# Semaphore waits of the rolled loops reworked so that none has a threshold of zero on the first trip (attention, GLA and MLP phases of a hand-synchronised block kernel)

A Trainium2 kernel in raw Bass, reviewed for correctness before it was run.

## The reference

~~~python
import jax, jax.numpy as jnp
from jax import lax
import numpy as np
D_MODEL = 2048
BATCH = 1
SEQ = 512
DEPTH = 1
CHUNK = 64
Q_BLOCK = 128
D_MIX = D_MODEL
FOX_WIDTH = D_MIX // 2
GLA_WIDTH = D_MIX - FOX_WIDTH
FOX_HEAD_DIM = 128
FOX_HEADS = FOX_WIDTH // FOX_HEAD_DIM
GLA_HEADS = 4
GLA_DV = GLA_WIDTH // GLA_HEADS
GLA_DK = GLA_DV // 2
GLA_KEY_WIDTH = GLA_HEADS * GLA_DK
GLA_GATE_RANK = 16
GLA_GATE_TEMP = 16.0
D_FF = 4 * D_MODEL
N_MOD = 6
EPS = 1e-6
IN_SIZES = (FOX_WIDTH, FOX_WIDTH, FOX_WIDTH, FOX_HEADS,
            GLA_KEY_WIDTH, GLA_KEY_WIDTH, GLA_WIDTH, GLA_GATE_RANK, GLA_WIDTH)
IN_OFFSETS = tuple(int(o) for o in np.cumsum(IN_SIZES)[:-1])
D_IN_PROJ = int(sum(IN_SIZES))
kernel_name = "hymba_fox_gla_sandwich_adaln_block"
def rmsnorm(x, g):
    xf = x.astype(jnp.float32)
    y = xf * lax.rsqrt(jnp.mean(xf * xf, axis=-1, keepdims=True) + EPS)
    return (y * g.astype(jnp.float32)).astype(x.dtype)
def head_rmsnorm(x, g):
    xf = x.astype(jnp.float32)
    y = xf * lax.rsqrt(jnp.mean(xf * xf, axis=-1, keepdims=True) + EPS)
    return (y * g.astype(jnp.float32)).astype(x.dtype)
def forgetting_attention(q, k, v, log_f):
    s = q.shape[1]
    scale = FOX_HEAD_DIM ** -0.5
    cum = jnp.transpose(jnp.cumsum(log_f, axis=1), (0, 2, 1))
    neg = jnp.finfo(jnp.float32).min
    outs = []
    for i in range(s // Q_BLOCK):
        q0, q1 = i * Q_BLOCK, (i + 1) * Q_BLOCK
        qb, kb, vb = q[:, q0:q1], k[:, :q1], v[:, :q1]
        logits = jnp.einsum('bqhd,bkhd->bhqk', qb, kb,
                            preferred_element_type=jnp.float32) * scale
        bias = cum[:, :, q0:q1, None] - cum[:, :, None, :q1]
        q_pos = jnp.arange(q0, q1)[:, None]
        k_pos = jnp.arange(q1)[None, :]
        logits = jnp.where(q_pos >= k_pos, logits + bias, neg)
        p = jax.nn.softmax(logits, axis=-1)
        outs.append(jnp.einsum('bhqk,bkhd->bqhd', p.astype(vb.dtype), vb))
    return jnp.concatenate(outs, axis=1)
def gla_chunk_causal(q, k, v, log_a):
    b, s, h, dk = q.shape
    dv = v.shape[-1]
    nc = s // CHUNK
    qc = q.reshape(b, nc, CHUNK, h, dk).astype(jnp.float32) * (dk ** -0.5)
    kc = k.reshape(b, nc, CHUNK, h, dk).astype(jnp.float32)
    vc = v.reshape(b, nc, CHUNK, h, dv).astype(jnp.float32)
    la = log_a.reshape(b, nc, CHUNK, h, dk)
    cum = jnp.cumsum(la, axis=2)
    total = cum[:, :, -1]
    k_dec = kc * jnp.exp(total[:, :, None] - cum)
    u = jnp.einsum('bnchk,bnchv->nbhkv', k_dec, vc)
    decay = jnp.transpose(jnp.exp(total), (1, 0, 2, 3))
    def step(state, inp):
        d_n, u_n = inp
        state = d_n[..., None] * state + u_n
        return state, state
    init = jnp.zeros((b, h, dk, dv), jnp.float32)
    _, states = lax.scan(step, init, (decay, u))
    o = jnp.einsum('bnchk,nbhkv->bnchv', qc, states)
    return o.reshape(b, s, h, dv).astype(v.dtype)
def token_mixer(h, w_in, b_fgate, w_gla_a2, b_gla_a2, g_fox_out, g_gla_out, w_out):
    b, s, _ = h.shape
    proj = h @ w_in
    fq, fk, fv, ff, gq, gk, gv, ga, gr = jnp.split(proj, IN_OFFSETS, axis=-1)
    log_f = jax.nn.log_sigmoid((ff + b_fgate).astype(jnp.float32))
    fox = forgetting_attention(fq.reshape(b, s, FOX_HEADS, FOX_HEAD_DIM),
                               fk.reshape(b, s, FOX_HEADS, FOX_HEAD_DIM),
                               fv.reshape(b, s, FOX_HEADS, FOX_HEAD_DIM), log_f)
    fox = head_rmsnorm(fox, g_fox_out).reshape(b, s, FOX_WIDTH)
    log_a = jax.nn.log_sigmoid((ga @ w_gla_a2 + b_gla_a2).astype(jnp.float32)) / GLA_GATE_TEMP
    gla = gla_chunk_causal(gq.reshape(b, s, GLA_HEADS, GLA_DK),
                           gk.reshape(b, s, GLA_HEADS, GLA_DK),
                           gv.reshape(b, s, GLA_HEADS, GLA_DV),
                           log_a.reshape(b, s, GLA_HEADS, GLA_DK))
    gla = head_rmsnorm(gla, g_gla_out).reshape(b, s, GLA_WIDTH) * jax.nn.silu(gr)
    return jnp.concatenate([fox, gla], axis=-1) @ w_out
def squared_relu_mlp(h, w_mlp_in, w_mlp_out):
    return jnp.square(jax.nn.relu(h @ w_mlp_in)) @ w_mlp_out
def setup_inputs(seed: int = 0) -> dict:
    key = jax.random.key(seed)
    ks = jax.random.split(key, 20)
    nrm = lambda k, shape, s: jax.random.normal(k, shape, jnp.float32) * s
    gain = lambda k, shape: 1.0 + nrm(k, shape, 0.02)
    L = DEPTH
    return {
        "x": nrm(ks[0], (BATCH, SEQ, D_MODEL), 1.0),
        "c": nrm(ks[1], (BATCH, D_MODEL), 1.0),
        "w_ada": nrm(ks[2], (L, D_MODEL, N_MOD * D_MODEL), 0.5 * D_MODEL ** -0.5),
        "b_ada": nrm(ks[3], (L, N_MOD * D_MODEL), 0.02),
        "g_pre_mix": gain(ks[4], (L, D_MODEL)),
        "g_post_mix": gain(ks[5], (L, D_MODEL)),
        "w_in": nrm(ks[6], (L, D_MODEL, D_IN_PROJ), D_MODEL ** -0.5),
        "b_fgate": 2.0 + nrm(ks[7], (L, FOX_HEADS), 0.1),
        "w_gla_a2": nrm(ks[8], (L, GLA_GATE_RANK, GLA_KEY_WIDTH), GLA_GATE_RANK ** -0.5),
        "b_gla_a2": nrm(ks[9], (L, GLA_KEY_WIDTH), 0.02),
        "g_fox_out": gain(ks[10], (L, FOX_HEADS, FOX_HEAD_DIM)),
        "g_gla_out": gain(ks[11], (L, GLA_HEADS, GLA_DV)),
        "w_out": nrm(ks[12], (L, D_MIX, D_MODEL), D_MIX ** -0.5),
        "g_pre_mlp": gain(ks[13], (L, D_MODEL)),
        "g_post_mlp": gain(ks[14], (L, D_MODEL)),
        "w_mlp_in": nrm(ks[15], (L, D_MODEL, D_FF), D_MODEL ** -0.5),
        "w_mlp_out": nrm(ks[16], (L, D_FF, D_MODEL), D_FF ** -0.5),
    }
def reference(x, c, w_ada, b_ada, g_pre_mix, g_post_mix, w_in, b_fgate, w_gla_a2,
              b_gla_a2, g_fox_out, g_gla_out, w_out, g_pre_mlp, g_post_mlp,
              w_mlp_in, w_mlp_out):
    c_act = jax.nn.silu(c)
    for i in range(DEPTH):
        mod = (c_act @ w_ada[i] + b_ada[i])[:, None, :]
        shift_m, scale_m, gate_m, shift_f, scale_f, gate_f = jnp.split(mod, N_MOD, axis=-1)
        h = rmsnorm(x, g_pre_mix[i]) * (1.0 + scale_m) + shift_m
        y = token_mixer(h, w_in[i], b_fgate[i], w_gla_a2[i], b_gla_a2[i],
                        g_fox_out[i], g_gla_out[i], w_out[i])
        x = x + gate_m * rmsnorm(y, g_post_mix[i])
        h = rmsnorm(x, g_pre_mlp[i]) * (1.0 + scale_f) + shift_f
        y = squared_relu_mlp(h, w_mlp_in[i], w_mlp_out[i])
        x = x + gate_f * rmsnorm(y, g_post_mlp[i])
    return x
_drawn_inputs = setup_inputs
def setup_inputs(seed=0):
    import zlib
    import numpy as np
    out = dict(_drawn_inputs(seed))
    spreads = {}
    factors = {'g_pre_mix': 6.624,
     'g_post_mix': 21.421,
     'b_fgate': 6.149,
     'b_gla_a2': 8.0,
     'g_fox_out': 200.0,
     'g_gla_out': 70.855,
     'g_pre_mlp': 84.828,
     'g_post_mlp': 106.097}
    for name, (base, spread) in spreads.items():
        noise = np.random.default_rng([zlib.crc32(name.encode()), seed]).standard_normal(out[name].shape)
        drawn = base * np.exp(spread * noise) if base else spread * noise
        out[name] = __import__('jax').numpy.asarray(drawn.astype(out[name].dtype))
    for name, factor in factors.items():
        out[name] = (out[name] * factor).astype(out[name].dtype)
    return out
~~~

## The kernel before

This version passed the check below.

Parts that the change does not touch are left out, as marked.

~~~python
from contextlib import ExitStack
import numpy as np
import concourse.bass as bass
from concourse import mybir
F32 = mybir.dt.float32
F32R = mybir.dt.float32r
ALU = mybir.AluOpType
ACT = mybir.ActivationFunctionType
AX_X = mybir.AxisListType.X
P = 128
KIB = 1024
def build_block(nc, x, c, w_ada, b_ada, g_pre_mix, g_post_mix, w_in, b_fgate, w_gla_a2, b_gla_a2,
                g_fox_out, g_gla_out, w_out, g_pre_mlp, g_post_mlp, w_mlp_in, w_mlp_out, out):
    _, SEQ, D = x.shape
    KT = D // P
    TB = SEQ // P
    FOX_HEADS, FOX_DIM = g_fox_out.shape[1:]
    GLA_HEADS, GLA_DV = g_gla_out.shape[1:]
    RANK, GLA_KEYS = w_gla_a2.shape[1:]
    GLA_DK = GLA_KEYS // GLA_HEADS
    FOX_WIDTH = FOX_HEADS * FOX_DIM
    GLA_WIDTH = GLA_HEADS * GLA_DV
    D_FF = w_mlp_in.shape[2]
    CHUNK = 64
    NCH = SEQ // CHUNK
    EPS = 1e-6
    GATE_TEMP = 16.0
    MASKED = float(np.finfo(np.float32).min)
    assert FOX_DIM == P and GLA_DK == P and GLA_DV == 2 * P and SEQ == 512 and KT == 16
    FF_COL = 3 * FOX_WIDTH
    GQ_COL = FF_COL + FOX_HEADS
    GK_COL = GQ_COL + GLA_KEYS
    GV_COL = GK_COL + GLA_KEYS
    GA_COL = GV_COL + GLA_WIDTH
    GR_COL = GA_COL + RANK
    TILES = 6
    FOX_GROUPS = FOX_HEADS // 2
    GROUPS = FOX_GROUPS + GLA_HEADS
    QA, QB, KA, KB, VA, VB = range(6)
    GQ, GK, GV0, GV1, GR0, GR1 = range(6)
    MM_G = KT // 2
    MM_O = KT // 4
    CG = D // 512
    FBLK = 1024
    FT = FBLK // P
    FBS = D_FF // FBLK
    M_OUT = GROUPS * MM_G
    M_MLP = M_OUT + CG * MM_O
    MM_F = 2 * MM_O + CG * 2
    FOX_DMAS, GLA_DMAS = 2, 4
    RAW_GLA = 16 * FOX_DMAS * (FOX_GROUPS * MM_G // 2)
    RAW_OUT = RAW_GLA + 16 * GLA_DMAS * (GLA_HEADS * MM_G // 2)
    RAW_MLP = RAW_OUT + 16 * (CG * MM_O // 2)
    SHIFT_M, SCALE_M, GATE_M, SHIFT_F, SCALE_F, GATE_F = [n * D for n in range(6)]
    Q_F = KT
    Q_GM = 2 * KT
    Q_GF = Q_GM + KT // 2
# ... lines 58 to 64 left out
    with ExitStack() as ctx:
        base = 16512
        R_A = base
        R_B = R_A + 64 * KIB
        R_C = R_B + 32 * KIB
        R_G = R_C + 48 * KIB
        R_T = R_G + 12 * KIB
        R_AD = R_G + 32 * KIB
        R_GG = R_AD + 16 * KIB
        R_K = R_GG + 8 * KIB
# ... lines 75 to 84 left out
        x_res = at("x_res", [P, TB, D], R_B)
        hid_hi = at("hid_hi", [P, FT, SEQ], R_B, F32R)
        hid_lo = at("hid_lo", [P, FT, SEQ], R_B + 16 * KIB, F32R)
        hid_tmp = at("hid_tmp", [P, FT, SEQ], R_B + 16 * KIB)
        w_raw = [at(f"w_raw{s}", [P, 2048], R_C + 8 * KIB * s) for s in range(2)]
        w_hi = [at(f"w_hi{s}", [P, 2048], R_C + 8 * KIB * (2 + s), F32R) for s in range(2)]
# ... lines 91 to 156 left out
        bank = [ctx.enter_context(nc.psum_tensor(f"bank{b}", [P, 512], F32)) for b in range(8)]
        BA, BB = bank[6], bank[7]
        cum_dram = nc.dram_tensor("cum_scratch", (FOX_HEADS, SEQ), F32, kind="Internal").ap()
        x1_dram = nc.dram_tensor("x1_scratch", (SEQ, D), F32, kind="Internal").ap()
        x1_t = x1_dram.rearrange("(t p) d -> p t d", p=P)
        def sem(name):
            return ctx.enter_context(nc.semaphore(name))
# ... lines 164 to 180 left out
        tile_sum = sem("tile_sum")
        ev_act = sem("ev_act")
        ev_dve = sem("ev_dve")
        consts = sem("consts")
# ... lines 185 to 210 left out
        mod_lo = sem("mod_lo")
        fvt, fvc, fqk, fbr, fsm, fexp, fpt, fptc, fpv, fob, fss, frn, fon = [
            sem(n) for n in ("fox_v_tr", "fox_v_tok", "fox_qk", "fox_bias", "fox_max",
                             "fox_exp", "fox_p_tr", "fox_p_tok", "fox_pv", "fox_out", "fox_ss",
                             "fox_rstd", "fox_norm")]
        (gz, gaz, gln, gdf, gde, gkd, gvt, gvc, gkt, gkc, gu, gst, go, goc, gss, grn, gon, gre, gsg,
         gt, gcat) = [
            sem(n) for n in ("gla_z", "gla_abs", "gla_ln", "gla_cum", "gla_decay", "gla_kd", "gla_v_tr",
                             "gla_v_tok", "gla_k_tr", "gla_k_tok", "gla_u", "gla_state", "gla_o",
# ... lines 220 to 236 left out
        h_sum = sem("h_sum")
        h_relu = sem("h_relu")
        h_sq = sem("h_sq")
        h_hi = sem("h_hi")
        h_lo = sem("h_lo")
        y2_sum = sem("y2_sum")
        y2_add = sem("y2_add")
        o_ss_a = sem("o_ss_a")
        o_ss_d = sem("o_ss_d")
# ... lines 246 to 262 left out
        def _(sp):
# ... lines 264 to 274 left out
            def load_gla(h, mm):
                slot_free((FOX_GROUPS + h) * MM_G + mm)
                dst = group_view(w_raw[mm % 2])
                k = slice(2 * mm, 2 * mm + 2)
# ... lines 279 to 291 left out
            def load_m2(fb, cg, mm):
                slot_free(M_MLP + fb * MM_F + 2 * MM_O + cg * 2 + mm)
                sp.dma_start(wide_view(w_raw[mm % 2]),
                             w_m2_t[:, bass.ds(fb * FT + 4 * mm, 4), cg * 512:cg * 512 + 512])\
                    .then_inc(w_in_s[mm % 2], 16)
            def load_ada(q, col_a, col_b, buf, name):
# ... lines 298 to 323 left out
                    sp.wait_ge(ada_sum, q - 1)
                load_ada(q, q * P + SCALE_M, q * P + SHIFT_M, (ada0, ada1)[q % 2], q % 2)
                if q == 0:
                    load_fox(0, 0, wait=False)
                if q == 1:
                    load_fox(0, 1, wait=False)
                if q % 2 == 0 and 2 <= q < KT - 2:
                    load_fox(0, q // 2 + 1, wait=True)
                if q == 3:
                    sp.wait_ge(wm_zero, 1)
                    sp.dma_start(wm_raw[:, :, 0:RANK], w_in_t[:, :, GA_COL:GA_COL + RANK]).then_inc(wm_in, 16)
                    sp.dma_start(wm_raw[:, :, 32:32 + FOX_HEADS], w_in_t[:, :, FF_COL:FF_COL + FOX_HEADS])\
                        .then_inc(wm_in, 16)
            def load_cumb(f):
                sp.wait_ge(fbr, 8 * f)
                for n in range(2):
                    sp.dma_start(cumb[n][:, :], cum_dram[bass.ds(2 * f + n, 1), :].to_broadcast([P, SEQ]))\
                        .then_inc(cumb_in, 16)
            MOD_AT = {1: 0, 3: 1, 5: 2, 7: 3}
            with sp.Fori(1, FOX_GROUPS) as r:
                for mm in range(MM_G):
                    load_fox(r, mm)
                    if mm == 0:
                        sp.wait_ge(cum_out, 16)
                        load_cumb(r - 1)
                    if mm in MOD_AT:
                        k = (r - 1) * 4 + MOD_AT[mm]
                        if mm == 1:
                            sp.wait_ge(misc_sum, 1)
                        load_mod_f(k + Q_F, k)
            for mm in range(MM_G):
                load_gla(0, mm)
                if mm == 0:
                    load_cumb(FOX_GROUPS - 1)
                if mm in MOD_AT:
                    k = 12 + MOD_AT[mm]
                    load_mod_f(k + Q_F, k)
            with sp.Fori(0, GLA_HEADS - 1) as h:
                for mm in range(MM_G):
                    load_gla(h + 1, mm)
                    if mm == 0:
                        sp.wait_ge(gz, h)
                        sp.dma_start(a2h[:, :], w_gla_a2[0, :, bass.ds(h * P, P)]).then_inc(a2_in, 16)
                    if mm in (1, 5):
                        k = h * 2 + mm // 4
                        load_gate(k + Q_GM, k, GATE_M, g_post_mix)
            sp.wait_ge(gz, GLA_HEADS - 1)
            sp.dma_start(a2h[:, :], w_gla_a2[0, :, (GLA_HEADS - 1) * P:GLA_HEADS * P]).then_inc(a2_in, 16)
            for cg in range(CG):
                for mm in range(MM_O):
                    load_out(cg, mm)
                    if cg == 0 and mm in (0, MM_O - 1):
                        k = (GLA_HEADS - 1) * 2 + (mm > 0)
                        load_gate(k + Q_GM, k, GATE_M, g_post_mix)
                if cg == 1:
                    sp.wait_ge(cat_hi, KT)
                    sp.wait_ge(cat_lo, KT)
                    for t in range(TB):
                        sp.dma_start(x_res[:, t, :], x_t[:, t, :]).then_inc(xres_in[t], 16)
            with sp.Fori(0, FBS) as fb:
                for half in range(2):
                    for mm in range(MM_O):
# ... lines 386 to 391 left out
            sp.wait_ge(x1_out, 16 * TB)
            sp.wait_ge(w_used, M_MLP + (FBS - 1) * MM_F + 2 * MM_O)
            for t in range(TB):
                sp.dma_start(x1_end[:, t, :], x1_t[:, t, :]).then_inc(x1_in[t], 16)
# ... lines 396 to 400 left out
        def _(pe):
# ... lines 402 to 405 left out
            def group_steps(r, first, slot):
                for k in range(KT):
# ... lines 408 to 416 left out
                    for b in range(TILES):
                        if k == 0 and not first:
                            pe.wait_ge((ev_act, ev_dve)[b % 2], r * 3 - 2 + b // 2)
                        cols = slice(b * P, b * P + P)
                        last = split_mm(bank[b][:, :], (hi[:, cols], lo[:, cols]),
# ... lines 422 to 429 left out
                        slot(2 * k + 1)
            def ada_columns(q):
                pe.wait_ge(ada_acc, q + 1)
                pe.wait_ge(ada_col, q)
                pe.matmul(BA[:, 0:1], acc[:, 0:P], ones[:, 0:1], start=True, stop=True)
                pe.matmul(BA[:, 1:2], acc[:, P:2 * P], ones[:, 0:1], start=True, stop=True).then_inc(ada_sum, 1)
            def ada_rows(q, dst):
                pe.wait_ge(ada_acc, q + 1)
                pe.wait_ge(ada_col, q)
                pe.matmul(dst[:, 0:2 * P], ones[:, :], acc[:, :], start=True, stop=True).then_inc(ada_sum, 1)
            def fox_slot(s, f):
                if s == 0:
                    pe.wait_ge(ev_act, 3 * f + 3)
                    pe.wait_ge(ev_dve, 3 * f + 3)
                    pe.wait_ge(fob, 9 * f)
                    for t in range(TB):
                        last = pe.transpose(BB[:, t * P:t * P + P], grp[:, VA, t * P:t * P + P], ident[:, :])
                    last.then_inc(fvt, 1)
                if s == 1:
                    pe.wait_ge(fsm, 8 * f + 1)
                    for t in range(TB):
                        last = pe.transpose(BA[:, t * P:t * P + P], grp[:, VB, t * P:t * P + P], ident[:, :])
                    last.then_inc(fvt, 1)
                if s % 3 == 0 and s // 3 < 8:
                    j = s // 3
                    i = j % TB
                    if j:
                        pe.wait_ge(fsm, 8 * f + j)
                    if j == 1:
                        pe.wait_ge(fvc, 2 * f + 2)
# ... lines 460 to 464 left out
                if s % 3 == 2 and s // 3 < 8:
                    j = s // 3
                    pe.wait_ge(fexp, 8 * f + j + 1)
                    if j == 0:
                        pe.wait_ge(fvc, 2 * f + 1)
                    else:
                        pe.wait_ge(fob, 9 * f + j)
                    for t in range(j % TB + 1):
                        last = pe.transpose(BB[:, t * P:t * P + P], prob[:, t * P:t * P + P], ident[:, :])
                    last.then_inc(fpt, 1)
                if s % 3 == 1 and 4 <= s <= 25:
                    j = (s - 4) // 3
# ... lines 477 to 482 left out
                    for t in range(i + 1):
                        last = pe.matmul(BB[:, 0:P], prob_t[:, t * P:t * P + P], fv_tok[:, j // TB, t, :],
                                         start=(t == 0), stop=(t == i))
                    last.then_inc(fpv, 1)
                if s == 28:
                    pe.wait_ge(fob, 9 * f + 8)
                    fox_out_transpose(f, 7).then_inc(fpv, 1)
            def fox_out_transpose(f, j):
                pe.wait_ge(fon, 8 * f + j + 1)
                return pe.transpose(BB[:, P:2 * P], f_o[:, :], ident[:, :])
            def gla_slot(s, h, ada):
                if s == 0:
                    pe.wait_ge(ev_act, 3 * (h + FOX_GROUPS) + 3)
                    pe.wait_ge(ev_dve, 3 * (h + FOX_GROUPS) + 3)
                    pe.wait_ge(a2_in, 16 * (h + 1))
                    pe.wait_ge(gcat, 2 * h)
                    pe.wait_ge(fob, 9 * FOX_GROUPS)
                    pe.wait_ge(fsm, 8 * FOX_GROUPS)
                    pe.wait_ge(ada_col, h * 2 + Q_GM)
                    pe.matmul(BA[:, :], a2h[:, :], ga_t[:, :], start=True, stop=True).then_inc(gz, 1)
                if s in (1, 3):
                    if s == 3:
                        pe.wait_ge(gvc, 2 * h + 1)
                    for t in range(TB):
                        last = pe.transpose(BB[:, t * P:t * P + P], grp[:, GV0 + s // 2, t * P:t * P + P], ident[:, :])
                    last.then_inc(gvt, 1)
                if s == 7:
                    pe.wait_ge(gkd, h + 1)
                    for t in range(TB):
                        last = pe.transpose(BA[:, t * P:t * P + P], g_e[:, t * P:t * P + P], ident[:, :])
                    last.then_inc(gkt, 1)
                if s in (10, 13):
# ... lines 515 to 519 left out
                    for n in range(4):
                        t, rows = (n + 4 * (s == 13)) // 2, slice(CHUNK * (n % 2), CHUNK * (n % 2) + CHUNK)
                        last = pe.matmul((BA, BB)[n % 2][:, (n // 2) * GLA_DV:(n // 2 + 1) * GLA_DV],
                                         kd_tok[rows, t, :], gv_tok[rows, t, :], start=True, stop=True)
                    last.then_inc(gu, 1)
                if s in (16, 17):
                    if s == 16:
# ... lines 527 to 537 left out
                if s in (23, 24):
# ... lines 539 to 542 left out
                    for t in range(TB):
                        last = pe.transpose((BA, BB)[half][:, t * P:t * P + P],
                                            g_o[:, t, half * P:half * P + P], ident[:, :])
                    last.then_inc(gt, 1)
                if s == 30:
                    pe.wait_ge(gcat, 2 * h + 1)
                    ada_rows(ada + 1, BA)
            pe.wait_ge(consts, 1)
# ... lines 551 to 587 left out
            FOX_ADA = {11: 0, 17: 1, 26: 2, 31: 3}
            def fox_ada_slot(s, f):
                if s in FOX_ADA:
                    j = min(s // 3, 7)
                    pe.wait_ge(fsm, 8 * f + j + 1)
                    ada_columns(4 * f + FOX_ADA[s] + Q_F)
            def fox_slots(f):
# ... lines 595 to 605 left out
            pe.wait_ge(cumq_ready, 1)
            with pe.Fori(1, FOX_GROUPS) as r:
                group_steps(r, False, fox_slots(r - 1))
            group_steps(FOX_GROUPS, False, fox_slots(FOX_GROUPS - 1))
            with pe.Fori(0, GLA_HEADS - 1) as h:
                group_steps(h + (FOX_GROUPS + 1), False, lambda s: gla_slot(s, h, h * 2 + Q_GM))
            def out_steps(cg):
                for k in range(KT):
# ... lines 614 to 620 left out
                    for t in range(TB):
                        if k == 0:
                            if cg == 0:
                                pe.wait_ge((ev_act, ev_dve)[t % 2], GROUPS * 3 - 2 + t // 2)
                            else:
                                pe.wait_ge((y_act, y_dve)[t % 2], 2 * cg - 1 + t // 2)
# ... lines 627 to 640 left out
            pe.wait_ge(ada_col, Q_GF)
            pe.wait_ge(gcat, 2 * GLA_HEADS)
            for k in range(KT):
                if k >= 4:
# ... lines 645 to 649 left out
            with pe.Fori(0, FBS) as fb:
                for half in range(2):
                    for k in range(KT):
                        s, m = (k // 4) % 2, M_MLP + fb * MM_F + half * MM_O + k // 4
                        hi, lo = wide_view(w_hi[s])[:, k % 4, :], wide_view(w_lo[s])[:, k % 4, :]
                        if k % 4 == 0:
                            pe.wait_ge(hi_done, m + 1)
                            pe.wait_ge(lo_done, m + 1)
                        if half == 0:
                            pe.wait_ge(mod_lo, KT + k + 1)
                        for b in range(4):
                            if k == 0:
                                if half == 0:
                                    pe.wait_ge((y_act, y_dve)[b % 2], 2 * CG)
                                    pe.wait_ge(h_relu, fb * FT)
                                else:
                                    pe.wait_ge(h_relu, fb * FT + b + 1)
                            last = split_mm(bank[b][:, :], (hi[:, b * P:b * P + P], lo[:, b * P:b * P + P]),
                                            (in_hi[:, k, :], in_lo[:, k, :]), k == 0, k == KT - 1)
                            if k == KT - 1 and b < 3:
                                last.then_inc(h_sum, 1)
                        if k % 4 == 3:
                            last.then_inc(w_used, 1)
                    if half == 0:
                        pe.wait_ge(y2_add, fb * 16)
                        ada_rows(fb + Q_GF, bank[7])
                for cg in range(CG):
                    for k in range(FT):
                        s, m = (k // 4) % 2, M_MLP + fb * MM_F + 2 * MM_O + cg * 2 + k // 4
                        hi, lo = wide_view(w_hi[s])[:, k % 4, :], wide_view(w_lo[s])[:, k % 4, :]
                        if k % 4 == 0:
                            pe.wait_ge(hi_done, m + 1)
                            pe.wait_ge(lo_done, m + 1)
                        if cg == 0:
                            pe.wait_ge(h_lo, fb * FT + k + 1)
                        for t in range(TB):
                            if k == 0:
                                if cg:
                                    pe.wait_ge(y2_add, fb * 16 + cg * 4 - 3 + t)
                                else:
                                    pe.wait_ge(y2_add, fb * 16)
                                if cg == 0 and t == 3:
                                    pe.wait_ge(ada_col, fb + Q_GF + 1)
                            cols = slice(t * P, t * P + P)
                            last = split_mm(bank[4 + t][:, :], (hid_hi[:, k, cols], hid_lo[:, k, cols]), (hi, lo),
                                            k == 0, k == FT - 1)
                            if k == FT - 1 and t < TB - 1:
                                last.then_inc(y2_sum, 1)
                        if k % 4 == 3:
                            last.then_inc(w_used, 1)
        @block.scalar
        def _(act):
            def split_hi(m, arrived, n, view=slice(0, 2048)):
                act.wait_ge(w_in_s[n], arrived)
                act.wait_ge(w_used, m - 1)
                act.activation(w_hi[n][:, view], w_raw[n][:, view], ACT.Copy).then_inc(hi_done, 1)
            WIDE, NARROW = slice(0, 2048), slice(0, 2 * TILES * P)
# ... lines 707 to 709 left out
            def evict_group(r, scaled):
                for b in range(0, TILES, 2):
                    act.wait_ge(tile_sum, r * (TILES - 1) + b + 1)
                    act.activation(grp[:, b, :], bank[b][:, :], ACT.Copy,
                                   scale=FOX_DIM ** -0.5 if scaled and b == QA else 1.0).then_inc(ev_act, 1)
            def fox_tiles_free(f):
                act.wait_ge(fqk, 8 * f + 8)
                act.wait_ge(fvt, 2 * f + 2)
            def gla_tiles_free(h):
                act.wait_ge(go, 2 * h + 2)
                act.wait_ge(gkd, h + 1)
                act.wait_ge(gvt, 2 * h + 2)
                act.wait_ge(gsg, h + 1)
            def fox_slot(s, f):
                if s == 0:
                    act.wait_ge(cumb_in, 32 * (f + 1))
                    fox_bias(f, 0)
                if s == 1:
                    act.wait_ge(fpv, 9 * f)
                    act.wait_ge(fvt, 2 * f + 1)
                    act.activation(fv_tok[:, 0, :, :], BB[:, :].rearrange("p (t d) -> p t d", t=TB), ACT.Copy)\
                        .then_inc(fvc, 1)
                    act.wait_ge(fvt, 2 * f + 2)
                    act.activation(fv_tok[:, 1, :, :], BA[:, :].rearrange("p (t d) -> p t d", t=TB), ACT.Copy)\
                        .then_inc(fvc, 1)
                if s % 3 == 1 and s // 3 < 8:
                    j = s // 3
                    n = (j % TB + 1) * P
                    act.wait_ge(fsm, 8 * f + j + 1)
                    act.wait_ge(fpt, 8 * f + j)
                    act.activation(prob[:, 0:n], logit[:, 0:n], ACT.Exp, bias=neg_max[:, j:j + 1],
                                   accum_out=row_sum[:, j:j + 1]).then_inc(fexp, 1)
                if s % 3 == 2 and s // 3 < 7:
                    fox_bias(f, s // 3 + 1)
                if s % 3 == 0 and 3 <= s <= 24:
                    j = s // 3 - 1
                    n = (j % TB + 1) * P
                    act.wait_ge(fpt, 8 * f + j + 1)
                    act.wait_ge(fpv, 9 * f + j)
                    act.activation(prob_t[:, 0:n], BB[:, 0:n], ACT.Copy).then_inc(fptc, 1)
            def fox_bias(f, j):
                i, head = j % TB, 2 * f + j // TB
                act.wait_ge(fsm, 8 * f + j)
                act.activation(bias[:, 0:(i + 1) * P], cumb[j // TB][:, 0:(i + 1) * P], ACT.Identity,
                               scale=-1.0, bias=cumq[:, i, bass.ds(head, 1)]).then_inc(fbr, 1)
            def gla_slot(s, h):
                if s == 2:
                    act.wait_ge(gaz, h + 1)
                    act.activation(g_e[:, :], g_e[:, :], ACT.Exp)
                    act.drain()
                    act.activation(g_e[:, :], g_e[:, :], ACT.Ln, bias=1.0).then_inc(gln, 1)
                if s in (2, 4):
                    half = s // 2 - 1
                    act.wait_ge(gvt, 2 * h + s // 2)
                    act.wait_ge(gu, 2 * h)
                    act.activation(gv_tok[:, :, half * P:half * P + P],
                                   BB[:, :].rearrange("p (t d) -> p t d", t=TB), ACT.Copy).then_inc(gvc, 1)
                if s == 5:
                    act.wait_ge(gdf, h + 1)
                    act.activation(g_dif[:, :, :], g_dif[:, :, :], ACT.Exp, scale=1.0 / GATE_TEMP)
                    act.activation(decay[:, :], g_cum[:, :, CHUNK - 1], ACT.Exp, scale=1.0 / GATE_TEMP)\
                        .then_inc(gde, 1)
                if s == 8:
                    act.wait_ge(gkt, h + 1)
                    act.wait_ge(gu, 2 * h)
                    act.activation(kd_tok[:, :, :], BA[:, :].rearrange("p (t d) -> p t d", t=TB), ACT.Copy)\
                        .then_inc(gkc, 1)
                if s in (17, 18):
                    n = s - 17
                    act.wait_ge(go, 2 * h + n + 1)
                    act.wait_ge(gt, 2 * h)
                    act.activation(g_o[:, 2 * n:2 * n + 2, :],
                                   (BA, BB)[n][:, :].rearrange("p (t d) -> p t d", t=2), ACT.Copy,
                                   scale=GLA_DK ** -0.5).then_inc(goc, 1)
                if s == 19:
                    act.activation(sig[:, :, :], grp[:, GR0:GR1 + 1, :], ACT.Exp, scale=-1.0).then_inc(gre, 1)
            act.wait_ge(cols_ready, 1)
            act.activation(c_act[:, :], cols_a[:, C_C:C_C + KT], ACT.Exp, scale=-1.0).then_inc(ce_ready, 1)
            for t in range(TB):
                act.wait_ge(x_in[t], 16)
                if t:
                    act.drain()
                act.activation(x_junk[:, :], x_raw[:, t, :], ACT.Square, accum_out=ss[:, t:t + 1]).then_inc(x_ss, 1)
            for m in range(2):
                act.wait_ge(w_in_s[m], arrived_fox(0, m))
# ... lines 795 to 823 left out
            def group(r, work, arrived, r0):
                split_hi(r * MM_G, arrived(r - r0, 0), 0, NARROW)
                for s in range(4 * MM_G):
                    work(s)
                    if s % 4 == 1:
                        next_hi_group(r, s // 4, arrived, r0)
            with act.Fori(1, FOX_GROUPS) as r:
                group(r, lambda s: fox_slot(s, r - 1), arrived_fox, 0)
                fox_tiles_free(r - 1)
                evict_group(r, True)
            group(FOX_GROUPS, lambda s: fox_slot(s, FOX_GROUPS - 1), arrived_gla, FOX_GROUPS)
            fox_tiles_free(FOX_GROUPS - 1)
            evict_group(FOX_GROUPS, False)
            with act.Fori(0, GLA_HEADS - 1) as h:
                group(h + (FOX_GROUPS + 1), lambda s: gla_slot(s, h), arrived_gla, FOX_GROUPS)
                gla_tiles_free(h)
                evict_group(h + (FOX_GROUPS + 1), False)
            def cat_half(k):
                act.activation(in_hi[:, k, :], cat[:, k, :], ACT.Copy).then_inc(cat_hi, 1)
            split_hi(M_OUT, arrived_out(0, 0), 0)
            act.wait_ge(w_used, M_OUT)
            act.wait_ge(gcat, 2 * (GLA_HEADS - 1))
            for k in range(4):
                cat_half(k)
            for s in range(2 * KT):
# ... lines 849 to 853 left out
                if s == 27:
                    for k in (KT - 2, KT - 1):
                        act.wait_ge(gcat, 2 * GLA_HEADS - KT + k + 1)
                        cat_half(k)
            def evict_y(cg):
# ... lines 859 to 884 left out
            def hidden(fb, half):
                def relu(b):
                    if b < 3:
                        act.wait_ge(h_sum, fb * 6 + half * 3 + b + 1)
                    else:
                        act.wait_ge(w_used, M_MLP + fb * MM_F + half * MM_O + MM_O)
                    act.activation(hid_tmp[:, half * 4 + b, :], bank[b][:, :], ACT.Relu).then_inc(h_relu, 1)
                def hi(b):
                    act.wait_ge(h_sq, fb * FT + half * 4 + b + 1)
                    act.activation(hid_hi[:, half * 4 + b, :], hid_tmp[:, half * 4 + b, :], ACT.Copy).then_inc(h_hi, 1)
                act.wait_ge(w_used, M_MLP + fb * MM_F)
                relu(0)
                for b in range(1, 4):
                    relu(b)
                    hi(b - 1)
                hi(3)
            with act.Fori(0, FBS) as fb:
                for mm in range(MM_F):
                    split_hi(M_MLP + fb * MM_F + mm, arrived_mlp(fb, mm), mm % 2)
                    if mm == MM_O:
                        hidden(fb, 0)
                    if mm == 2 * MM_O:
                        hidden(fb, 1)
            for t in range(0, TB, 2):
                act.wait_ge(y2_add, FBS * 16 - (TB - 1) + t)
                act.activation(x_res[:, t, :], y[:, t, :], ACT.Square, accum_out=ss4[:, t:t + 1]).then_inc(o_ss_a, 1)
        @block.vector
        def _(dve):
            def split_lo(m, n, view=slice(0, 2048)):
                dve.wait_ge(hi_done, m + 1)
                dve.wait_ge(w_used, m - 1)
                dve.tensor_tensor(w_lo[n][:, view], w_raw[n][:, view], w_hi[n][:, view].bitcast(F32), ALU.subtract)\
                    .then_inc(lo_done, 1)
            NARROW = slice(0, 2 * TILES * P)
            def evict_group(r, scaled):
                for b in range(1, TILES, 2):
                    if b < TILES - 1:
                        dve.wait_ge(tile_sum, r * (TILES - 1) + b + 1)
                    else:
# ... lines 924 to 953 left out
            def gate_row(q, k, src):
                dve.wait_ge(bg_in, 32 * (q - Q_GM + 1))
                dve.wait_ge(ada_sum, q + 1)
                part = gg[:, bass.ds(k * 2 * P, 2 * P)]
                dve.tensor_tensor(part, src[:, 0:2 * P], bg_bc[:, 0, :], ALU.add)
                dve.drain()
                dve.tensor_tensor(part, part, bg_bc[:, 1, :], ALU.mult).then_inc(ada_col, 1)
            F_PAIR = {6: 0, 13: 1, 21: 2, 28: 3}
            F_COL = {11: 0, 17: 1, 26: 2, 31: 3}
            def fox_slot(s, f):
                if s % 3 == 0 and s // 3 < 8:
                    j = s // 3
                    n = (j % TB + 1) * P
                    diag = slice(n - P, n)
                    dve.wait_ge(fexp, 8 * f + j)
                    dve.wait_ge(fbr, 8 * f + j + 1)
                    dve.wait_ge(fqk, 8 * f + j + 1)
                    dve.tensor_tensor(bias[:, diag], bias[:, diag], causal[:, :], ALU.min)
                    dve.drain()
                    dve.tensor_tensor_reduce(logit[:, 0:n], BA[:, 0:n], bias[:, 0:n], 1.0, MASKED,
                                             ALU.add, ALU.max, row_max[:, j:j + 1])
                    dve.drain()
                    dve.tensor_scalar(neg_max[:, j:j + 1], row_max[:, j:j + 1], -1.0, None, ALU.mult)\
                        .then_inc(fsm, 1)
                if s in F_COL:
                    k = 4 * f + F_COL[s]
                    mod_columns(k + Q_F, k, BA, C_SCF, C_SHF, C_GPRE2)
                if s % 3 == 1 and 4 <= s <= 25:
                    j = (s - 4) // 3
                    dve.wait_ge(fexp, 8 * f + j + 1)
                    dve.reciprocal(row_inv[:, j:j + 1], row_sum[:, j:j + 1])
                    dve.drain()
                    dve.wait_ge(fpv, 9 * f + j + 1)
                    if j:
                        fox_store(f, j - 1)
                    dve.tensor_scalar(f_o[:, :], BB[:, 0:P], row_inv[:, j:j + 1], None, ALU.mult).then_inc(fob, 1)
                    dve.drain()
                    dve.tensor_tensor_reduce(f_junk[:, :], f_o[:, :], f_o[:, :], 1.0 / FOX_DIM, EPS, ALU.mult, ALU.add,
# ... lines 992 to 996 left out
                if s == 28:
                    dve.wait_ge(fpv, 9 * f + 9)
                    fox_store(f, 7).then_inc(fob, 1)
                    dve.drain()
                if s in F_PAIR:
# ... lines 1002 to 1006 left out
            def gla_slot(s, h, ada):
                if s == 0:
                    dve.drain()
                    dve.wait_ge(gz, h + 1)
                    dve.tensor_scalar(g_z[:, :], BA[:, :], cols_b[:, bass.ds(h + B_A2, 1)], None, ALU.add)
                    dve.drain()
# ... lines 1013 to 1026 left out
                if s in (10, 13):
                    n0 = 4 * (s == 13)
                    dve.wait_ge(gu, 2 * h + 1 + (s == 13))
                    for n in range(n0, n0 + 4):
                        u = (BA, BB)[n % 2][:, (n - n0) // 2 * GLA_DV:((n - n0) // 2 + 1) * GLA_DV]
# ... lines 1032 to 1060 left out
                if s in (24, 25):
                    half = s - 24
                    dve.drain()
                    dve.wait_ge(gt, 2 * h + half + 1)
                    row = cat[:, bass.ds(h * 2 + (FOX_HEADS + half), 1), :].rearrange("p o n -> p (o n)")
                    dve.scalar_tensor_tensor(row, (BA, BB)[half][:, :], cols_b[:, bass.ds(h * 2 + (B_GGLA + half), 1)],
                                             sig[:, half, :], ALU.mult, ALU.mult).then_inc(gcat, 1)
                if s == 31:
                    gate_row(ada + 1, ada - Q_GM + 1, BA)
# ... lines 1070 to 1131 left out
            def group(r, work):
                split_lo(r * MM_G, 0, NARROW)
                for s in range(4 * MM_G):
                    work(s)
                    if s % 4 == 1 and s // 4 + 1 < MM_G:
                        split_lo(r * MM_G + s // 4 + 1, (s // 4 + 1) % 2, NARROW)
            with dve.Fori(1, FOX_GROUPS) as r:
                group(r, lambda s: fox_slot(s, r - 1))
                fox_tiles_free(r - 1)
                evict_group(r, True)
            group(FOX_GROUPS, lambda s: fox_slot(s, FOX_GROUPS - 1))
            fox_tiles_free(FOX_GROUPS - 1)
            evict_group(FOX_GROUPS, False)
            with dve.Fori(0, GLA_HEADS - 1) as h:
                group(h + (FOX_GROUPS + 1), lambda s: gla_slot(s, h, h * 2 + Q_GM))
                gla_tiles_free(h)
                evict_group(h + (FOX_GROUPS + 1), False)
            def cat_half(k):
                dve.wait_ge(cat_hi, k + 1)
# ... lines 1151 to 1187 left out
                    .then_inc(x1_add, 1)
                if t % 2 == 0:
                    dve.wait_ge(xres_in[t], 16)
                    dve.drain()
                    dve.tensor_tensor(x_res[:, t, :], x_res[:, t, :], y[:, t, :], ALU.add).then_inc(x1_ready, 1)
            for k in range(KT):
                dve.wait_ge(x_tr, KT + k + 1)
                dve.tensor_scalar(in_tmp[:, k, :], bank[4 + k % 4][:, :], mod_a[:, k:k + 1], mod_b[:, k:k + 1],
                                  ALU.mult, ALU.add).then_inc(mod_tmp, 1)
                if k:
                    modulated_lo(k - 1, KT + k - 1)
            modulated_lo(KT - 1, 2 * KT - 1)
            dve.wait_ge(xn2_ready, TB)
            dve.wait_ge(x_tr, 2 * KT)
            dve.memset(y[:, :, :], 0.0)
            dve.drain()
            def hidden(fb, half):
                def square(b):
                    dve.wait_ge(h_relu, fb * FT + half * 4 + b + 1)
                    dve.tensor_tensor(hid_tmp[:, half * 4 + b, :], hid_tmp[:, half * 4 + b, :],
                                      hid_tmp[:, half * 4 + b, :], ALU.mult).then_inc(h_sq, 1)
                def lo(b):
                    dve.wait_ge(h_hi, fb * FT + half * 4 + b + 1)
                    dve.tensor_tensor(hid_lo[:, half * 4 + b, :], hid_tmp[:, half * 4 + b, :],
                                      hid_hi[:, half * 4 + b, :].bitcast(F32), ALU.subtract).then_inc(h_lo, 1)
                square(0)
                for b in range(1, 4):
                    square(b)
                    lo(b - 1)
                lo(3)
            def add_y2(fb, cg):
                for t in range(TB):
# ... lines 1220 to 1223 left out
                    part = y[:, t, cg * 512:cg * 512 + 512]
                    dve.tensor_tensor(part, bank[4 + t][:, :], part, ALU.add).then_inc(y2_add, 1)
            with dve.Fori(0, FBS) as fb:
                for mm in range(MM_F):
                    split_lo(M_MLP + fb * MM_F + mm, mm % 2)
# ... lines 1229 to 1251 left out
        def _(pool):
# ... lines 1253 to 1278 left out
            def fox(f):
                MUL = {5: 0, 10: 1, 18: 2, 25: 3}
# ... lines 1281 to 1288 left out
            def gla(h):
# ... lines 1290 to 1292 left out
                ada_second(h * 2 + Q_GM + 1)
            with pool.Fori(0, FOX_GROUPS - 1) as f:
                fox(f)
            fox(FOX_GROUPS - 1)
            with pool.Fori(0, GLA_HEADS - 1) as h:
                gla(h)
# ... lines 1299 to 1305 left out
            for t in range(TB):
                pool.wait_ge(x1_ss, t + 1)
                inverse_root(rstd[:, t:t + 1], ms[:, t:t + 1], ss4[:, t:t + 1], D).then_inc(x1_rstd, 1)
            with pool.Fori(0, FBS) as fb:
                ada_second(fb + Q_GF)
            pool.wait_ge(o_ss_a, 2)
            pool.wait_ge(o_ss_d, 1)
            inverse_root(rstd[:, 0:TB], ms[:, 0:TB], ss4[:, :], D).then_inc(o_rstd, 1)
_INS = ["x", "c", "w_ada", "b_ada", "g_pre_mix", "g_post_mix", "w_in", "b_fgate", "w_gla_a2", "b_gla_a2",
        "g_fox_out", "g_gla_out", "w_out", "g_pre_mlp", "g_post_mlp", "w_mlp_in", "w_mlp_out"]
def kernel(**inputs):
# ... lines 1317 to 1320 left out
    for name in _INS:
        a = np.ascontiguousarray(inputs[name])
        arrays[f"in_{name}"] = a
        args.append(nc.dram_tensor(f"in_{name}", a.shape, mybir.dt.from_np(a.dtype), kind="ExternalInput").ap())
    shape = inputs["x"].shape
    args.append(nc.dram_tensor("out", shape, F32, kind="ExternalOutput").ap())
# ... lines 1327 to 1330 left out
~~~

## The change

Many waits in the rolled loops have a threshold that is a multiple of the loop variable, so on the first trip they wait for zero and order nothing. The change removes such waits where another wait already gives the ordering. For two DMA refills it substitutes the first ScalarE eviction of the previous group. For the MLP accumulator it lets the clearing memset count as the first `y2_add` increment and moves every threshold on that semaphore up by one.

~~~diff
--- before.py
+++ after.py
@@ -334,9 +334,9 @@
                     sp.dma_start(wm_raw[:, :, 0:RANK], w_in_t[:, :, GA_COL:GA_COL + RANK]).then_inc(wm_in, 16)
                     sp.dma_start(wm_raw[:, :, 32:32 + FOX_HEADS], w_in_t[:, :, FF_COL:FF_COL + FOX_HEADS])\
                         .then_inc(wm_in, 16)
             def load_cumb(f):
-                sp.wait_ge(fbr, 8 * f)
+                sp.wait_ge(ev_act, 3 * f + 1)
                 for n in range(2):
                     sp.dma_start(cumb[n][:, :], cum_dram[bass.ds(2 * f + n, 1), :].to_broadcast([P, SEQ]))\
                         .then_inc(cumb_in, 16)
             MOD_AT = {1: 0, 3: 1, 5: 2, 7: 3}
@@ -361,9 +361,9 @@
             with sp.Fori(0, GLA_HEADS - 1) as h:
                 for mm in range(MM_G):
                     load_gla(h + 1, mm)
                     if mm == 0:
-                        sp.wait_ge(gz, h)
+                        sp.wait_ge(ev_act, 3 * (FOX_GROUPS + h) + 1)
                         sp.dma_start(a2h[:, :], w_gla_a2[0, :, bass.ds(h * P, P)]).then_inc(a2_in, 16)
                     if mm in (1, 5):
                         k = h * 2 + mm // 4
                         load_gate(k + Q_GM, k, GATE_M, g_post_mix)
@@ -440,9 +440,8 @@
             def fox_slot(s, f):
                 if s == 0:
                     pe.wait_ge(ev_act, 3 * f + 3)
                     pe.wait_ge(ev_dve, 3 * f + 3)
-                    pe.wait_ge(fob, 9 * f)
                     for t in range(TB):
                         last = pe.transpose(BB[:, t * P:t * P + P], grp[:, VA, t * P:t * P + P], ident[:, :])
                     last.then_inc(fvt, 1)
                 if s == 1:
@@ -494,9 +493,8 @@
                 if s == 0:
                     pe.wait_ge(ev_act, 3 * (h + FOX_GROUPS) + 3)
                     pe.wait_ge(ev_dve, 3 * (h + FOX_GROUPS) + 3)
                     pe.wait_ge(a2_in, 16 * (h + 1))
-                    pe.wait_ge(gcat, 2 * h)
                     pe.wait_ge(fob, 9 * FOX_GROUPS)
                     pe.wait_ge(fsm, 8 * FOX_GROUPS)
                     pe.wait_ge(ada_col, h * 2 + Q_GM)
                     pe.matmul(BA[:, :], a2h[:, :], ga_t[:, :], start=True, stop=True).then_inc(gz, 1)
@@ -660,9 +658,8 @@
                         for b in range(4):
                             if k == 0:
                                 if half == 0:
                                     pe.wait_ge((y_act, y_dve)[b % 2], 2 * CG)
-                                    pe.wait_ge(h_relu, fb * FT)
                                 else:
                                     pe.wait_ge(h_relu, fb * FT + b + 1)
                             last = split_mm(bank[b][:, :], (hi[:, b * P:b * P + P], lo[:, b * P:b * P + P]),
                                             (in_hi[:, k, :], in_lo[:, k, :]), k == 0, k == KT - 1)
@@ -670,9 +667,9 @@
                                 last.then_inc(h_sum, 1)
                         if k % 4 == 3:
                             last.then_inc(w_used, 1)
                     if half == 0:
-                        pe.wait_ge(y2_add, fb * 16)
+                        pe.wait_ge(y2_add, fb * 16 + 1)
                         ada_rows(fb + Q_GF, bank[7])
                 for cg in range(CG):
                     for k in range(FT):
                         s, m = (k // 4) % 2, M_MLP + fb * MM_F + 2 * MM_O + cg * 2 + k // 4
@@ -684,11 +681,11 @@
                             pe.wait_ge(h_lo, fb * FT + k + 1)
                         for t in range(TB):
                             if k == 0:
                                 if cg:
-                                    pe.wait_ge(y2_add, fb * 16 + cg * 4 - 3 + t)
+                                    pe.wait_ge(y2_add, fb * 16 + cg * 4 - 2 + t)
                                 else:
-                                    pe.wait_ge(y2_add, fb * 16)
+                                    pe.wait_ge(y2_add, fb * 16 + 1)
                                 if cg == 0 and t == 3:
                                     pe.wait_ge(ada_col, fb + Q_GF + 1)
                             cols = slice(t * P, t * P + P)
                             last = split_mm(bank[4 + t][:, :], (hid_hi[:, k, cols], hid_lo[:, k, cols]), (hi, lo),
@@ -724,9 +721,8 @@
                 if s == 0:
                     act.wait_ge(cumb_in, 32 * (f + 1))
                     fox_bias(f, 0)
                 if s == 1:
-                    act.wait_ge(fpv, 9 * f)
                     act.wait_ge(fvt, 2 * f + 1)
                     act.activation(fv_tok[:, 0, :, :], BB[:, :].rearrange("p (t d) -> p t d", t=TB), ACT.Copy)\
                         .then_inc(fvc, 1)
                     act.wait_ge(fvt, 2 * f + 2)
@@ -735,22 +731,25 @@
                 if s % 3 == 1 and s // 3 < 8:
                     j = s // 3
                     n = (j % TB + 1) * P
                     act.wait_ge(fsm, 8 * f + j + 1)
-                    act.wait_ge(fpt, 8 * f + j)
+                    if j:
+                        act.wait_ge(fpt, 8 * f + j)
                     act.activation(prob[:, 0:n], logit[:, 0:n], ACT.Exp, bias=neg_max[:, j:j + 1],
                                    accum_out=row_sum[:, j:j + 1]).then_inc(fexp, 1)
                 if s % 3 == 2 and s // 3 < 7:
                     fox_bias(f, s // 3 + 1)
                 if s % 3 == 0 and 3 <= s <= 24:
                     j = s // 3 - 1
                     n = (j % TB + 1) * P
                     act.wait_ge(fpt, 8 * f + j + 1)
-                    act.wait_ge(fpv, 9 * f + j)
+                    if j:
+                        act.wait_ge(fpv, 9 * f + j)
                     act.activation(prob_t[:, 0:n], BB[:, 0:n], ACT.Copy).then_inc(fptc, 1)
             def fox_bias(f, j):
                 i, head = j % TB, 2 * f + j // TB
-                act.wait_ge(fsm, 8 * f + j)
+                if j:
+                    act.wait_ge(fsm, 8 * f + j)
                 act.activation(bias[:, 0:(i + 1) * P], cumb[j // TB][:, 0:(i + 1) * P], ACT.Identity,
                                scale=-1.0, bias=cumq[:, i, bass.ds(head, 1)]).then_inc(fbr, 1)
             def gla_slot(s, h):
                 if s == 2:
@@ -760,9 +759,8 @@
                     act.activation(g_e[:, :], g_e[:, :], ACT.Ln, bias=1.0).then_inc(gln, 1)
                 if s in (2, 4):
                     half = s // 2 - 1
                     act.wait_ge(gvt, 2 * h + s // 2)
-                    act.wait_ge(gu, 2 * h)
                     act.activation(gv_tok[:, :, half * P:half * P + P],
                                    BB[:, :].rearrange("p (t d) -> p t d", t=TB), ACT.Copy).then_inc(gvc, 1)
                 if s == 5:
                     act.wait_ge(gdf, h + 1)
@@ -770,15 +768,13 @@
                     act.activation(decay[:, :], g_cum[:, :, CHUNK - 1], ACT.Exp, scale=1.0 / GATE_TEMP)\
                         .then_inc(gde, 1)
                 if s == 8:
                     act.wait_ge(gkt, h + 1)
-                    act.wait_ge(gu, 2 * h)
                     act.activation(kd_tok[:, :, :], BA[:, :].rearrange("p (t d) -> p t d", t=TB), ACT.Copy)\
                         .then_inc(gkc, 1)
                 if s in (17, 18):
                     n = s - 17
                     act.wait_ge(go, 2 * h + n + 1)
-                    act.wait_ge(gt, 2 * h)
                     act.activation(g_o[:, 2 * n:2 * n + 2, :],
                                    (BA, BB)[n][:, :].rearrange("p (t d) -> p t d", t=2), ACT.Copy,
                                    scale=GLA_DK ** -0.5).then_inc(goc, 1)
                 if s == 19:
@@ -905,9 +901,9 @@
                         hidden(fb, 0)
                     if mm == 2 * MM_O:
                         hidden(fb, 1)
             for t in range(0, TB, 2):
-                act.wait_ge(y2_add, FBS * 16 - (TB - 1) + t)
+                act.wait_ge(y2_add, FBS * 16 - (TB - 2) + t)
                 act.activation(x_res[:, t, :], y[:, t, :], ACT.Square, accum_out=ss4[:, t:t + 1]).then_inc(o_ss_a, 1)
         @block.vector
         def _(dve):
             def split_lo(m, n, view=slice(0, 2048)):
@@ -964,9 +960,10 @@
                 if s % 3 == 0 and s // 3 < 8:
                     j = s // 3
                     n = (j % TB + 1) * P
                     diag = slice(n - P, n)
-                    dve.wait_ge(fexp, 8 * f + j)
+                    if j:
+                        dve.wait_ge(fexp, 8 * f + j)
                     dve.wait_ge(fbr, 8 * f + j + 1)
                     dve.wait_ge(fqk, 8 * f + j + 1)
                     dve.tensor_tensor(bias[:, diag], bias[:, diag], causal[:, :], ALU.min)
                     dve.drain()
@@ -1198,9 +1195,9 @@
                     modulated_lo(k - 1, KT + k - 1)
             modulated_lo(KT - 1, 2 * KT - 1)
             dve.wait_ge(xn2_ready, TB)
             dve.wait_ge(x_tr, 2 * KT)
-            dve.memset(y[:, :, :], 0.0)
+            dve.memset(y[:, :, :], 0.0).then_inc(y2_add, 1)
             dve.drain()
             def hidden(fb, half):
                 def square(b):
                     dve.wait_ge(h_relu, fb * FT + half * 4 + b + 1)
~~~

## The check

The check is the build for the chip, then a run in the instruction-level simulator with its race detector on. The run must end, and the outputs must be finite and agree with the reference within bounds. The ways it can end:

A. it passes
B. a data race: two accesses to the same memory (SBUF, PSUM or DRAM) that nothing orders, a PSUM bank conflict among them
C. a semaphore race: a wait that different increments can meet, or an increment or clear that is not ordered with a wait and can change what the wait sees
D. deadlock or hang: instructions wait on each other for ever, whether the build finds the cycle, the simulator stops, or the run times out
E. NaN or inf turns up in an output or on the way
F. wrong values: finite, but they differ from the reference by more than the check allows
G. a read of memory that was never written or still holds another tile's data, or an access out of bounds
H. the build refuses the kernel: no space, an operand or instruction that the hardware rules do not allow, or a check of the builder such as low-precision accumulation
I. the chip stops the program with an error

## The review, before the run

Each removed wait guarded the reuse of a buffer or bank. For each, the question is whether a remaining wait still implies it.

**`load_cumb`, now `ev_act >= 3*f+1`.**
- It guards `cumb` against ScalarE's `fox_bias` reads for f-1. ScalarE runs those reads inside `group(f, ...)`, then `evict_group(f)`, which takes `ev_act` from 3f+1 to 3f+3.
- Slot 22 of that group waits `fsm >= 8f`, and VectorE raises that only after `fbr >= 8f`. The order holds by semaphores alone.
- Deadlock: SP now stalls after `load_fox(r, 0)` until group r-1 starts evicting. That needs loads (r-1, 0..7), `cumb` for r-2 and the mod loads of trip r-1, all issued earlier. `split_hi(r * MM_G)` comes after the eviction, so nothing waits on `load_fox(r, 1)`.
- For f=0 the threshold is 1. All eight group-0 loads and all sixteen `load_ada` calls precede the loop.
- For f=3 it is 10, the first eviction of group 3.

**`a2h`, now `ev_act >= 3*(FOX_GROUPS+h)+1`.**
- The values are 13, 16 and 19. For h=1, 16 is the eviction of group 5. Its `tile_sum` comes from PE after the `gz` matmul of h=0.
- No cycle: group 4+h uses only loads that SP issues before this wait.
- The final load keeps `gz >= 3`.

**PE slot 0, without `fob` and `gcat`.**
- BB is read by `fox_store(f, 7)` at slot 28, followed by a drain. `evict_group` on VectorE comes later, so `ev_dve >= 3f+3` implies `fob >= 9f`.
- The `gcat` reads at slots 24 and 25 precede `ev_dve >= 3(h+4)+3` in the same way. The slot 31 `gate_row` read of BA is still covered by `ada_col`.
- The last head needs 24, which `evict_group(7)` supplies.

**ScalarE fox removals.**
- `fv_tok`: `fvt >= 2f+1` comes from PE after every PV matmul of f-1. VectorE also waited `fpv >= 9f` before its evictions.
- `prob`, j=0: ScalarE already waited `fpt >= 8f` at slot 24 of the previous pair.
- `prob_t`, j=0: `fpt >= 8f+1` follows the PV reads in PE order.
- `bias`, j=0: ScalarE waited `fsm >= 8f` at slot 22.

**VectorE `logit`, j=0.** VectorE waited `fexp >= 8f` at slot 25 of the previous pair.

**ScalarE GLA removals.**
- `gv_tok`, `kd_tok` and `g_o` are written after `gvt`, `gkt` and `go` of head h, which PE raises after all of head h-1. The Trainium skill's TensorE page says matmuls complete in program order. VectorE's waits on `gu` and `gt`, followed by `ev_dve`, also close the chain.

**MLP banks 0–3, without `h_relu >= fb*FT`.**
- In the previous trip PE waited `h_lo` up to (fb-1)*8+8 at cg=0. That follows `h_hi`, `h_sq` and `h_relu` for all eight tiles, so the ReLU reads are finished.

**`y2_add` shifted by one.**
- The memset makes 1. The add for (fb, cg, t) makes fb*16 + cg*4 + t + 2.
- PE waits fb*16 + cg*4 - 2 + t, exactly the add for (cg-1, t). At cg=0 and before `ada_rows` it waits fb*16+1, the end of the previous trip.
- ScalarE's final waits are FBS*16-2 and FBS*16, exactly the last adds for t=0 and t=2.
- Only VectorE increments the semaphore, in order. The memset precedes `split_lo(M_MLP)`, which PE already needs, so no deadlock arises at fb=0.

**Other checks.**
- `FOX_GROUPS + h` on a loop value already appears in `load_gla`. `if j:` tests a Python integer.
- `cumb_in` and `a2_in` still get no new increment before the consumer has passed its previous wait.
- Shapes, dtypes, arithmetic and initial writes are unchanged.

The least trusted place is `y2_add`: a consumer in the omitted lines with an old threshold would be one add early. The natural candidate, the VectorE tail, follows its own adds in program order, with a `dve.drain()` between. Next is the new first-trip wait of SP on `ev_act >= 1`, since part of ScalarE's prologue is not shown.

Chances: A 91%, B 3%, C 1%, D 3%, E 0.5%, F 0.5%, G 0.5%, H 0.5%, I 0%.
Forecast: A

## The result

The version passed the check.

## Which parts matter

Each of these was run through the same check:

- the change without its part at lines 674 to 728 (from `pe.wait_ge(y2_add, fb * 16)`) of the kernel before: failed with a data race ("PsumBankConflict: PSUM bank conflict (core 0): DVE READ(bank4) and the earlier PE WRITE(bank4) both use PSUM bank 4, partitions 0-31, and nothing orders them: the earlier instruction is PE instruction #4454 and engine DVE is only synchronized with PE instructions through #4442. Two engines may not access one 2048-byte PSUM bank within the same 32-partition quadrant at the same time, reads included and whether or not their bytes overlap (here partitions 0-127 on PE and 0-127 on DVE): the bank is one single-ported RAM per partition and the hardware does no")
- the change without its part at lines 739 to 752 (from `act.wait_ge(fpt, 8 * f + j)`) of the kernel before: passed the check
- the change without its part at lines 909 to 1202 (from `act.wait_ge(y2_add, FBS * 16 - (TB - 1) + t)`) of the kernel before: deadlocked ("DeadlockException: Deadlock detected! / simulate(): machine quiescent with 7 timeline(s) still parked — deadlock: /   core 0 I-4414: parked on SemWait { wait: SyncWait { sync_type: semaphore, id: 216, ant_name: Some("y2_add"), wait_mode: sem_ge_reg, wait_value: None, wait_reg: Some("PE_tmp_4410") }, receive_overhead_ns: 12 }")

## Why

The full change passed. The part that carries the most weight is the shift of `y2_add`, and two runs with a part left out decide it.

**The shifted semaphore.** `dve.memset(y[:, :, :], 0.0).then_inc(y2_add, 1)` makes the first increment. The add for (fb, cg, t) then brings the count to fb*16 + cg*4 + t + 2. For cg > 0, PE reuses `bank[4 + t]` after `pe.wait_ge(y2_add, fb * 16 + cg * 4 - 2 + t)`. That number is exactly the add for (cg-1, t), the last read of that bank.

One run kept the memset's increment but left PE's three old thresholds in place; it also kept ScalarE's `fpv >= 9f` wait. At fb=0, cg=1, t=0 the old wait is fb*16 + 4 - 3 + 0 = 1, and the memset alone satisfies it. PE may then write bank 4 before VectorE has read the cg=0 sum. That run failed with "PSUM bank conflict (core 0): DVE READ(bank4) and the earlier PE WRITE(bank4)", which fits this arithmetic. The message does not name the trip.

The opposite slip was also run. Without the memset's increment, with ScalarE's old final thresholds and with VectorE's unguarded `fexp` wait, the run deadlocked with PE parked on `y2_add`. In PE's code order, the first `y2_add` wait of trip fb=0 is the one before `ada_rows(fb + Q_GF, bank[7])`, and its threshold is 1. The cg=0 matmuls into `bank[4 + t]` come after it in PE's order. VectorE's first add reads those banks, so it comes after those matmuls, and without the memset that add is the first increment. PE waits for VectorE, and VectorE's add waits for matmuls that PE has not reached. The register threshold in the message fits a wait inside the loop; that it is this particular wait is read from the code.

With the memset's increment there is no such cycle. The memset precedes VectorE's `split_lo(M_MLP + ...)`, and PE already needs the `lo_done` that it raises.

**ScalarE's tail.** With FBS = 8 the last adds for t=0 and t=2 make 126 and 128. `FBS * 16 - (TB - 2) + t` gives 126 and 128. The old formula, beside the memset's increment, would be one add early. That combination was not run.

**The `if j:` guards on ScalarE.** Putting the three unguarded waits back passed. With the full pass, this shows that both forms work. At j=0 the ordering was already there: for `fpt >= 8f`, ScalarE waited for the same count at slot 24 of the previous pair.

**The removed waits**, by reading:
- Banks 0–3 without `h_relu >= fb*FT` are covered by PE's waits `pe.wait_ge(h_lo, fb * FT + k + 1)` in the previous trip. Each `h_lo` follows `h_hi`, `h_sq` and `h_relu`.
- BB at PE's slot 0 is covered by `pe.wait_ge(ev_dve, 3 * f + 3)`, since VectorE evicts group f only after slot 28 of the previous pair, with its `fox_store(f, 7)`.
- `cumb` is covered by `sp.wait_ge(ev_act, 3 * f + 1)`. ScalarE evicts group f only after slot 22 has waited for `fsm >= 8f`, and that follows the last `fox_bias` of the previous pair.
- `a2h` is covered by the same kind of wait, at 13, 16 and 19.

**Not settled.** No run restores the `cumb`, `a2h`, `fob`, `gcat`, `h_relu`, `gu` or `gt` waits one at a time. Their safety rests on the full pass and on reading. In both failing runs the left-out part held other lines too, so the blame on `y2_add` comes from the messages and the arithmetic.

## On a chip

No run on a chip is shown. Several of the removals lean on completion order within one engine, and the PSUM page of the Trainium skill supports this for PE ("MATMULs start and complete in program order") and gives ScalarE and VectorE strict FIFO queues, which by itself is not a statement about completion. Whether the simulator models every hazard of dense semaphore traffic among engines on the chip is shown by nothing above.

## The review in hindsight

The review forecast A and was right. The step that decided it was the count "The add for (fb, cg, t) makes fb*16 + cg*4 + t + 2", set against each threshold on PE and ScalarE, together with the check that the memset precedes the `split_lo` that PE needs. The two failing runs broke exactly this agreement, one from each side, and `y2_add` was also the place the review trusted least.

Its slot-by-slot claims for the fox waits (slots 22, 24, 25 and 28 of the previous pair) hold when counted against the printed slot conditions. The run that restored ScalarE's `j == 0` waits passed, as the full change did without them. The SP wait it ranked second led to no deadlock in the check. No real flaw stands out.

## What to carry to other kernels

When an extra increment is added to a counting semaphore, list every waiter and recompute each threshold. Here an old threshold beside the new increment gave a PSUM bank conflict, and the new thresholds without the increment gave a deadlock. When a wait on buffer reuse is removed, name the remaining wait that implies it, and count its threshold on the first and the last trip.
